# A change to a kernel

A Trainium2 kernel in Tile. Each change is traced through the code before it is run; then its result is given, and at the end why.

## The inputs

From the reference program:

~~~python
D_MODEL = 1024
BATCH = 1
SEQ = 2048
DEPTH = 1
N_META = 16
MIX_WIDTH = D_MODEL
POOL_WIDTH = MIX_WIDTH // 2
POOL_WINDOWS = (2, 4, 8, 16)
POOL_GROUPS = len(POOL_WINDOWS)
POOL_GROUP_DIM = POOL_WIDTH // POOL_GROUPS
ATTN_WIDTH = MIX_WIDTH - POOL_WIDTH
N_HEADS = 4
V_DIM = ATTN_WIDTH // N_HEADS
QK_DIM = V_DIM // 2
QK_COLS = N_HEADS * 2 * QK_DIM
IN_COLS = POOL_WIDTH + 2 * QK_COLS + ATTN_WIDTH
D_FF = 2816
CONV_WIDTH = 3
Q_BLOCK = 128
EPS = 1e-6
kernel_name = "hymba_pool_diffattn_convglu"
_drawn_inputs = setup_inputs
def setup_inputs(seed: int = 0) -> dict:
    key = jax.random.key(seed)
    ks = jax.random.split(key, 20)
    f32 = jnp.float32
    nrm = lambda k, shape, s: (jax.random.normal(k, shape, f32) * s)
    Dp = DEPTH
    return {
        "x": nrm(ks[0], (BATCH, SEQ, D_MODEL), 1.0),
        "meta_tokens": nrm(ks[1], (N_META, D_MODEL), 1.0),
        "norm_mix_g": 1.0 + nrm(ks[2], (Dp, D_MODEL), 0.02),
        "w_in": nrm(ks[3], (Dp, D_MODEL, IN_COLS), D_MODEL ** -0.5),
        "w_pool": nrm(ks[4], (Dp, POOL_GROUPS, POOL_GROUP_DIM, POOL_GROUP_DIM), POOL_GROUP_DIM ** -0.5),
        "b_pool": nrm(ks[5], (Dp, POOL_GROUPS, POOL_GROUP_DIM), 0.02),
        "pool_scale": 1.0 + nrm(ks[6], (Dp, POOL_WIDTH), 0.05),
        "q_norm_g": 1.0 + nrm(ks[7], (Dp, QK_DIM), 0.02),
        "k_norm_g": 1.0 + nrm(ks[8], (Dp, QK_DIM), 0.02),
        "lambda_q1": nrm(ks[9], (Dp, QK_DIM), 0.1),
        "lambda_k1": nrm(ks[10], (Dp, QK_DIM), 0.1),
        "lambda_q2": nrm(ks[11], (Dp, QK_DIM), 0.1),
        "lambda_k2": nrm(ks[12], (Dp, QK_DIM), 0.1),
        "subln_g": 1.0 + nrm(ks[13], (Dp, V_DIM), 0.02),
        "w_out": nrm(ks[14], (Dp, MIX_WIDTH, D_MODEL), MIX_WIDTH ** -0.5),
        "norm_ffn_g": 1.0 + nrm(ks[15], (Dp, D_MODEL), 0.02),
        "w_up": nrm(ks[16], (Dp, D_MODEL, 2 * D_FF), D_MODEL ** -0.5),
        "conv_w": nrm(ks[17], (Dp, CONV_WIDTH, 2 * D_FF), 0.3) + jnp.array([0.0, 0.0, 1.0], f32)[None, :, None],
        "conv_b": nrm(ks[18], (Dp, 2 * D_FF), 0.02),
        "w_down": nrm(ks[19], (Dp, D_FF, D_MODEL), D_FF ** -0.5),
    }
def setup_inputs(seed=0):
    import zlib
    import numpy as np
    out = dict(_drawn_inputs(seed))
    spreads = {}
    factors = {'b_pool': 4.328,
     'q_norm_g': 5.251,
     'k_norm_g': 5.686,
     'lambda_q1': 7.69,
     'lambda_k1': 8.0,
     'subln_g': 5.651,
     'norm_ffn_g': 3.887,
     'conv_b': 4.372,
     'pool_scale': 4.313,
     'lambda_q2': 8.0,
     'lambda_k2': 8.0}
    for name, (base, spread) in spreads.items():
        noise = np.random.default_rng([zlib.crc32(name.encode()), seed]).standard_normal(out[name].shape)
        drawn = base * np.exp(spread * noise) if base else spread * noise
        out[name] = __import__('jax').numpy.asarray(drawn.astype(out[name].dtype))
    for name, factor in factors.items():
        out[name] = (out[name] * factor).astype(out[name].dtype)
    return out
~~~

## The kernel

This version passes the check below. Parts that the changes do not touch are left out, as marked.

~~~python
from contextlib import ExitStack
import concourse.bass as bass
import concourse.tile as tile
from concourse import mybir
from concourse.masks import make_identity
from concourse._compat import with_exitstack
F32 = mybir.dt.float32
F32R = mybir.dt.float32r
BF16 = mybir.dt.bfloat16
AF = mybir.ActivationFunctionType
ALU = mybir.AluOpType
AX = mybir.AxisListType
PSUM = bass.MemoryType.PSUM
P = 128
D = 1024
KC = D // P
NX = 2048
NM = 16
L = NX + NM
NB = NX // P
H = 4
DH = 64
FF = 2816
NF = FF // P
EPS = 1e-6
WINDOWS = (2, 4, 8, 16)
LAM_INIT = 0.2
# ... lines 28 to 35 stand in the diff
    tc: tile.TileContext,
    x, meta, norm_mix_g, w_in, w_pool, b_pool, pool_scale, q_norm_g, k_norm_g,
    lq1, lk1, lq2, lk2, subln_g, w_out, norm_ffn_g, w_up, conv_w, conv_b, w_down, out,
):
    nc = tc.nc
    nc.scalar.preload_act_table_set("natural_log_exp_and_others")
    x2 = x[0]
    out2 = out[0]
# ... lines 44 to 51 stand in the diff
    make_identity(nc, ident)
    ident_bf = const.tile([P, P], BF16, name="ident_bf")
    nc.vector.tensor_copy(ident_bf, ident)
    mask_f = const.tile([P, P], F32, name="mask_f")
    nc.gpsimd.memset(mask_f, 0.0)
    nc.gpsimd.affine_select(
        out=mask_f, in_=mask_f, pattern=[[-1, P]], compare_op=ALU.is_ge,
        fill=NEG, base=0, channel_multiplier=1,
    )
    mask_bf = const.tile([P, P], BF16, name="mask_bf")
    nc.vector.tensor_copy(mask_bf, mask_f)
# ... lines 63 to 71 left out
    nc.vector.tensor_scalar(qgain, qgain, DH ** -0.5, None, ALU.mult)
    sub_g = const.tile([P, 1], F32, name="sub_g")
    nc.sync.dma_start(sub_g, subln_g.rearrange("o d -> d o"))
    nc.vector.tensor_scalar(sub_g, sub_g, 1.0 - LAM_INIT, None, ALU.mult)
    bp = const.tile([P, 4], F32, name="bp")
    nc.sync.dma_start(bp, b_pool[0].rearrange("g p -> p g"))
    psc = const.tile([P, 4], F32, name="psc")
    nc.sync.dma_start(psc, pool_scale[0].rearrange("(g p) -> p g", p=P))
    lamv = const.tile([P, 4, DH], F32, name="lamv")
    for i, t in enumerate((lq1, lk1, lq2, lk2)):
        nc.sync.dma_start(lamv[:, i, :], t[0].partition_broadcast(P))
    lamp = const.tile([P, 2, DH], F32, name="lamp")
    nc.vector.tensor_tensor(lamp, lamv[:, 0::2, :], lamv[:, 1::2, :], ALU.mult)
    lams = const.tile([P, 2], F32, name="lams")
    nc.vector.tensor_reduce(lams, lamp, AX.X, ALU.add)
# ... lines 87 to 89 left out
    nc.vector.tensor_tensor(lamrow[:, 1:2], lams[:, 1:2], lams[:, 0:1], ALU.subtract)
    nc.vector.tensor_scalar(lamrow[:, 1:2], lamrow[:, 1:2], LAM_INIT, None, ALU.subtract)
    def rsqrt_small(pool, ms, shape, tag):
# ... lines 93 to 99 left out
        nc.vector.scalar_tensor_tensor(t, y, -0.5, y, ALU.mult, ALU.mult)
        nc.vector.tensor_tensor(t, t, ms, ALU.mult)
        nc.vector.scalar_tensor_tensor(r, t, 1.5, y, ALU.add, ALU.mult)
        return r
    def rms_rows(pool, h, T, tag):
        ss = pool.tile([P, 1], F32, name=f"{tag}_ss")[:T]
        junk = pool.tile([P, D], BF16, name=f"{tag}_junk", bufs=1)[:T]
        nc.scalar.activation(junk, h, AF.Square, accum_out=ss)
        nc.vector.tensor_scalar(ss, ss, 1.0 / D, EPS, ALU.mult, ALU.add)
        return rsqrt_small(pool, ss, [P, 1], tag)
    def split(src, hi, lo):
        nc.scalar.copy(hi, src)
        nc.vector.tensor_tensor(lo, src, hi.bitcast(F32), ALU.subtract)
    def transpose_split(ps_pool, n, T, hi, lo):
        for half in range(2):
            pt = ps_pool.tile([P, 4, P], F32, name="pt")
            for j in range(4):
                kc = half * 4 + j
                nc.tensor.transpose(pt[:, j, :T], n[:T, kc * P:(kc + 1) * P], ident[:T, :T])
            split(pt[:, :, :T], hi[:, half * 4:half * 4 + 4, :T], lo[:, half * 4:half * 4 + 4, :T])
    def mm3(ps, pairs):
        n = len(pairs)
        for i, (a_hi, a_lo, b_hi, b_lo) in enumerate(pairs):
            nc.tensor.matmul(ps, a_hi, b_hi, start=(i == 0), stop=False)
            nc.tensor.matmul(ps, a_hi, b_lo, start=False, stop=False)
            nc.tensor.matmul(ps, a_lo, b_hi, start=False, stop=(i == n - 1))
    LEFT = dict(side="left", reuse_waits="tile")
    RIGHT = dict(side="right", reuse_waits="tile")
    kv = [tc.alloc_tile_pool(name="kv0", bufs=1, **RIGHT), None]
    wip = tc.alloc_tile_pool(name="wip", bufs=1, **RIGHT)
    inp = tc.alloc_tile_pool(name="inp", bufs=2, **RIGHT)
    nrm = tc.alloc_tile_pool(name="nrm", bufs=2, **RIGHT)
    sml = ctx.enter_context(tc.tile_pool(name="sml", bufs=3, **LEFT))
    def load_w(h):
        whi, wlo = [], []
        src = w_in[0, :, 512:2048].rearrange("k (a c) -> k a c", a=3)[:, :, h * P:(h + 1) * P]
        for kc in range(KC):
            raw = wip.tile([P, 3 * P], F32, name="wraw", bufs=2)
            hi = wip.tile([P, 3 * P], F32R, name=f"whi{kc}")
            lo = wip.tile([P, 3 * P], F32R, name=f"wlo{kc}")
            nc.sync.dma_start(raw.rearrange("p (a c) -> p a c", a=3), src[kc * P:(kc + 1) * P])
            split(raw, hi, lo)
            whi.append(hi)
            wlo.append(lo)
        return whi, wlo
    def block(b):
        return (NM, 0) if b < 0 else (P, NM + b * P)
    def norm_block(b, ptr, g_row):
        T, pos = block(b)
        h = nrm.tile([P, D], F32, name="h", bufs=3)
        nc.sync.dma_start(h[:T], meta if b < 0 else x2[b * P:(b + 1) * P, :])
        r = rms_rows(nrm, h[:T], T, "n1")
        n = nrm.tile([P, D], F32, name="n")
        nc.vector.scalar_tensor_tensor(n[:T], h[:T], r, g_row[:T], ALU.mult, ALU.mult)
        if b % 2:
            nT = inp.tile([P, 2, KC, P], F32R, name="nT")
        else:
            nT = nrm.tile([P, 2, KC, P], F32R, name="nTa")
        transpose_split(ptr, n, T, nT[:, 0], nT[:, 1])
        nc.sync.dma_start(
            nT_d[:, :, :, pos:pos + T].rearrange("a k p t -> p (a k) t"),
            nT[:, :, :, :T].rearrange("p a k t -> p (a k) t").bitcast(F32))
        return nT
    def qkv_block(h, b, nT, whi, wlo, ppm, ptr):
        T, pos = block(b)
        ps = ppm.tile([P, 512], F32, name="pm")
        mm3(ps[:T, :3 * P], [(nT[:, 0, kc, :T], nT[:, 1, kc, :T], whi[kc], wlo[kc]) for kc in range(KC)])
        sq = inp.tile([P, 2 * P], F32, name="sq", bufs=1)
        nc.scalar.activation(sq[:T], ps[:T, :2 * P], AF.Square)
        ss = sml.tile([P, 4], F32, name="ssq")[:T]
        nc.vector.tensor_reduce(ss, sq[:T].rearrange("p (a d) -> p a d", d=DH), AX.X, ALU.add)
        nc.vector.tensor_scalar(ss, ss, 1.0 / DH, EPS, ALU.mult, ALU.add)
        vt = inp.tile([P, 2, P], F32R, name="vt")
        split(ps[:T, 2 * P:3 * P], vt[:T, 0], vt[:T, 1])
        nc.sync.dma_start(v_d[h][pos:pos + T], vt[:T].bitcast(F32))
        r2 = rsqrt_small(sml, ss, [P, 4], "qk")
        qn = inp.tile([P, 2 * P], F32, name="qn")
        nc.vector.tensor_tensor(
            qn[:T].rearrange("p (a d) -> p a d", d=DH),
            ps[:T, :2 * P].rearrange("p (a d) -> p a d", d=DH),
            r2.unsqueeze(2).broadcast_to([T, 4, DH]),
            ALU.mult,
        )
        return qn
    def qk_store(h, b, qn, ptr):
        T, pos = block(b)
        pt = ptr.tile([P, 4, P], F32, name="pt")
        qT = inp.tile([P, 2, 2, P], F32R, name="qT")
        for g, gain in enumerate((qgain, kgain)):
            nc.tensor.transpose(pt[:, g, :T], qn[:T, g * P:(g + 1) * P], ident[:T, :T])
            nc.scalar.activation(qT[:, 0, g, :T], pt[:, g, :T], AF.Copy, scale=gain)
            nc.vector.scalar_tensor_tensor(
                qT[:, 1, g, :T], pt[:, g, :T], gain, qT[:, 0, g, :T].bitcast(F32),
                ALU.mult, ALU.subtract,
            )
        nc.sync.dma_start(
            qk_d[h][:, :, :, pos:pos + T].rearrange("a s p t -> p (a s) t"),
            qT[:, :, :, :T].rearrange("p a s t -> p (a s) t").bitcast(F32),
        )
    def alloc_kv(h):
        pool = kv[h % 2]
        ks = pool.tile([P, 2, L], F32R, name=f"ks{h % 2}")
        vs = pool.tile([P, NB, 2, P], F32R, name=f"vs{h % 2}")
        vm = pool.tile([NM, 2, P], F32R, name=f"vm{h % 2}")
        return ks, vs, vm
    def load_kv(h, part, tiles):
        ks, vs, vm = tiles
        t0, t1 = (0 if part == 0 else NM + part * 512), NM + (part + 1) * 512
        for a in range(2):
            nc.sync.dma_start(
                ks[a * DH:(a + 1) * DH, :, t0:t1].bitcast(F32),
                qk_d[h][a, 1, :, t0:t1].rearrange("(c d) t -> d c t", c=2),
            )
        if part == 0:
            nc.sync.dma_start(vm.bitcast(F32), v_d[h][0:NM])
# ... lines 215 to 223 stand in the diff
        nc.sync.dma_start(g_row, norm_mix_g[0].partition_broadcast(P))
# ... lines 225 to 298 stand in the diff
            if b + 2 < NB:
                nTs.append(norm_block(b + 2, ptr, g_row))
            un = u_block(b, nT)
            if last is not None:
                qk_store(0, *last, ptr)
            if b % 4 == 0 and b > 0:
# ... lines 305 to 338 stand in the diff
        o = ap.tile([P, QP], F32, name="o")[:, :N]
        nc.scalar.copy(o, o_ps)
        sq = ap.tile([P, QP], F32, name="osq", bufs=1)[:, :N]
        nc.scalar.activation(sq, o, AF.Square)
        ms = ptr.tile([P, 512], F32, name="pt")[:, :N]
        nc.tensor.matmul(ms, ones_m, sq, start=True, stop=True)
        y = ap.tile([P, QP], F32, name="oy", bufs=1)[:, :N]
        t = ap.tile([P, QP], F32, name="osq", bufs=1)[:, :N]
        nc.scalar.activation(y, ms, AF.Ln, bias=eps_t)
        nc.scalar.activation(y, y, AF.Exp, scale=-0.5)
        nc.gpsimd.tensor_tensor(t, y, y, ALU.mult)
        nc.vector.scalar_tensor_tensor(t, ms, EPS, t, ALU.add, ALU.mult)
        nc.gpsimd.tensor_scalar(t, t, -0.5, 1.5, ALU.mult, ALU.add)
        nc.gpsimd.tensor_tensor(y, y, t, ALU.mult)
        nc.vector.scalar_tensor_tensor(o, o, sub_g, y, ALU.mult, ALU.mult)
        oh = ap.tile([P, 2, QP], F32R, name="oh")
        nc.scalar.copy(oh[:, 0, :N], o)
        nc.gpsimd.tensor_tensor(oh[:, 1, :N], o, oh[:, 0, :N].bitcast(F32), ALU.subtract)
        for dst, sl in stores:
            nc.sync.dma_start(dst, oh[:, :, sl].bitcast(F32))
    def load_q(h, n):
        qs = ap.tile([P, 2, 2, QP], F32R, name="qs")
        p0 = NM + n * QP
        for r in range(2):
            for a in range(2):
                nc.sync.dma_start(
                    qs[r * DH:(r + 1) * DH, :, a, :].bitcast(F32),
                    qk_d[h][a, 0, :, p0:p0 + QP].rearrange("(c d) t -> d c t", c=2),
                )
        return qs
    def scores(qs, n, ks, res):
        for ib in range(2):
# ... lines 371 to 376 left out
            pt = [ap.tile([P, L], F32, name="p1", bufs=P1_BUFS), ap.tile([P, L], F32, name="p2", bufs=P2_BUFS)]
            for c in range(2):
                for ch in range(npc):
                    k0, k1 = cuts[ch:ch + 2]
                    s_ps = pps.tile([P, 512], F32, name="s_ps")
                    src = s_ps[:, :k1 - k0]
                    diag = ch == npc - 1
                    for a in range(2):
                        nc.tensor.matmul(
                            src, qs[:, c, a, ib * P:(ib + 1) * P], ks[:, c, k0:k1],
                            start=(a == 0), stop=(a == 1 and not diag))
                    if diag:
                        nc.tensor.matmul(
                            s_ps[:, k1 - k0 - P:k1 - k0], ident_bf, mask_bf, start=False, stop=True)
                    nc.vector.tensor_reduce(nm[:, c, ch:ch + 1], src, AX.X, ALU.max, negate=True)
                    nc.scalar.activation(
                        pt[c][:, k0:k1], src, AF.Exp, bias=nm[:, c, ch:ch + 1],
                        accum_out=ls[:, c, ch:ch + 1])
                    yield 0.85e-3 * (k1 - k0)
            rr = sml.tile([P, 2], F32, name="rr")
            if npc == 1:
                nc.vector.reciprocal(rr, ls[:, :, 0])
                nc.vector.tensor_tensor(rr, rr, lamrow, ALU.mult)
                fac = rr.unsqueeze(2)
            else:
# ... lines 402 to 404 left out
                nc.vector.tensor_tensor(
                    fac, mn.unsqueeze(2).broadcast_to([P, 2, npc]), nm, ALU.subtract)
                nc.scalar.activation(fac, fac, AF.Exp)
                nc.vector.tensor_tensor(ls, fac, ls, ALU.mult)
                nc.vector.tensor_reduce(rr, ls, AX.X, ALU.add)
                nc.vector.reciprocal(rr, rr)
                nc.vector.tensor_tensor(rr, rr, lamrow, ALU.mult)
                nc.vector.tensor_tensor(fac, fac, rr.unsqueeze(2).broadcast_to([P, 2, npc]), ALU.mult)
            for ch in range(npc):
                k0, k1 = cuts[ch:ch + 2]
                a1 = pt[0][:, k0:k1]
                nc.scalar.activation(a1, a1, AF.Copy, scale=fac[:, 0, ch:ch + 1])
                nc.vector.scalar_tensor_tensor(
                    a1, pt[1][:, k0:k1], fac[:, 1, ch:ch + 1], a1, ALU.mult, ALU.add)
            res.append(pt[0])
    def values(h, n, a, vs, vm):
        o_ps = ppo.tile([P, 512], F32, name="o_ps")[:, :QP]
        def pv(vhi, vlo, at, q0, first, last):
            dst = o_ps[:, q0:]
            nc.tensor.matmul(dst, vhi, at[0], start=first, stop=False)
            nc.tensor.matmul(dst, vhi, at[1], start=False, stop=False)
            nc.tensor.matmul(dst, vlo, at[0], start=False, stop=last)
        pt = ptr.tile([P, 512], F32, name="pt")
        for ib in range(2):
            nc.tensor.transpose(pt[:NM, ib * P:(ib + 1) * P], a[ib][:, 0:NM], ident)
# ... lines 430 to 435 stand in the diff
            for jj in range(2):
                j = 2 * m + jj
                for ib in range(2):
                    if j > 2 * n + ib:
                        continue
                    off = jj * QP + (ib if m < n or jj == 0 else 0) * P
                    nc.tensor.transpose(
# ... lines 443 to 458 stand in the diff
    HEAD = sum(SC) + sum(VL)
    def weave(first, first_total, second, second_total):
        done_a = done_b = 0.0
        a_live = b_live = True
        while a_live or b_live:
            if a_live and (not b_live or done_a <= done_b):
                w = next(first, None)
                a_live = w is not None
                done_a += (w or 0) / first_total
            else:
                w = next(second, None)
                b_live = w is not None
                done_b += (w or 0) / second_total
            if w is not None:
                yield w
    carry = []
    def attend(h, ks, vs, vm):
        qs = load_q(h, 0)
        for n in range(NP):
# ... lines 478 to 480 left out
            if carry:
                va, tot = carry.pop()
                yield from weave(sc, SC[n], va, tot)
            else:
                yield from sc
            carry.append((values(h, n, a, vs, vm), VL[n]))
            qs = nxt
            if n == 0:
                yield None
    def project(h, out):
        whi, wlo = wcur
        tiles = alloc_kv(h)
        last = None
        for b in range(-1, NB):
            T, pos = block(b)
            nT = inp.tile([P, 2, KC, P], F32R, name="nT")
            nc.sync.dma_start(
                nT[:, :, :, :T].rearrange("p a k t -> p (a k) t").bitcast(F32),
                nT_d[:, :, :, pos:pos + T].rearrange("a k p t -> p (a k) t"))
            qn = qkv_block(h, b, nT, whi, wlo, ppm, ptr)
            if last is not None:
                qk_store(h, *last, ptr)
# ... lines 503 to 505 left out
            yield 1
        qk_store(h, *last, ptr)
        load_kv(h, 3, tiles)
        out.append(tiles)
        if h + 1 < H:
            out.append(load_w(h + 1))
    def meta_queries(op):
# ... lines 513 to 515 left out
        for h in range(H):
            nc.sync.dma_start(vm_all[:, :, h, :].bitcast(F32), v_d[h][0:NM])
            for r in range(2):
                rows = slice(r * DH, (r + 1) * DH)
# ... lines 520 to 525 left out
        sm_ps = pps.tile([P, 512], F32, name="s_ps")
# ... lines 527 to 532 left out
        nc.vector.tensor_tensor(
            s8v, sm_ps[:NM, 0:128].rearrange("p (a t) -> p a t", t=NM),
            mask_f[:NM, 0:NM].unsqueeze(1).broadcast_to([NM, 8, NM]), ALU.add)
        sm_m = op.tile([NM, 8], F32, name="sm_m", bufs=1)
        nc.vector.tensor_reduce(sm_m, s8v, AX.X, ALU.max)
        nc.vector.tensor_tensor(s8v, s8v, sm_m.unsqueeze(2).broadcast_to([NM, 8, NM]), ALU.subtract)
        nc.scalar.activation(s8v, s8v, AF.Exp)
        nc.vector.tensor_reduce(sm_m, s8v, AX.X, ALU.add)
        nc.vector.reciprocal(sm_m, sm_m)
        nc.vector.tensor_tensor(
            sm_m.rearrange("p (h c) -> p h c", c=2), sm_m.rearrange("p (h c) -> p h c", c=2),
            lamrow[:NM].unsqueeze(1).broadcast_to([NM, H, 2]), ALU.mult)
        nc.vector.tensor_tensor(s8v, s8v, sm_m.unsqueeze(2).broadcast_to([NM, 8, NM]), ALU.mult)
        am = op.tile([NM, H, NM], F32, name="am", bufs=1)
        s8p = s8v.rearrange("p (h c) t -> p h c t", c=2)
        nc.vector.tensor_tensor(am, s8p[:, :, 0], s8p[:, :, 1], ALU.add)
        pt = ptr.tile([P, 512], F32, name="pt")
        for h in range(H):
            nc.tensor.transpose(pt[:NM, h * NM:(h + 1) * NM], am[:, h], ident[:NM, :NM])
        amh = op.tile([NM, 2, H, NM], F32R, name="amh", bufs=1)
        split(pt[:NM, 0:H * NM].rearrange("p (h t) -> p h t", t=NM), amh[:, 0], amh[:, 1])
        om_ps = ptr.tile([P, 512], F32, name="pt")
        for h in range(H):
            mm3(om_ps[:, h * NM:(h + 1) * NM], [
# ... lines 557 to 563 stand in the diff
        done_m = done_s = 0.0
        live = side is not None
        for w in main:
            done_m += (w or 0) / main_total
            while live and done_s * lead <= done_m:
                w = next(side, None)
                live = w is not None
                done_s += (w or 0) / side_total
        while live:
            live = next(side, None) is not None
    cur = kv0
    for h in range(H):
        if h < H - 1:
            nxt = []
            drive(attend(h, *cur), HEAD, project(h + 1, nxt), NB + 1, LEAD)
            cur = nxt[0]
            wcur = nxt[-1]
        else:
            main = attend(h, *cur)
            while next(main) is not None:
                pass
# ... lines 585 to 611 stand in the diff
    NBK = 3
    TB = 342
    NIN = NBK * TB + 2
    TOK = 1024
# ... lines 616 to 627 stand in the diff
            raw, w_up[0, :, ch * P:(ch + 1) * P].rearrange("(k p) f -> p k f", p=P))
        wh = uwp.tile([P, KC, P], F32R, name="uwh")
# ... lines 630 to 655 stand in the diff
            nc.vector.scalar_tensor_tensor(xt[:T], xt[:T], r, g_row[:T], ALU.mult, ALU.mult)
# ... lines 657 to 678 stand in the diff
            tc.tile_pool(name="fs", bufs=1, **RIGHT) as sp, \
            tc.tile_pool(name="fg", bufs=3, **RIGHT) as gp, \
            tc.tile_pool(name="fpu", bufs=2, space=PSUM, reuse_waits="tile") as ppu, \
            tc.tile_pool(name="fpd", bufs=2, space=PSUM, reuse_waits="tile") as ppd:
        craw = cp.tile([2 * NF, 4, P], F32, name="craw")
        for t in range(3):
            nc.sync.dma_start(craw[:, t, :], conv_w[0, t].rearrange("(c p) -> c p", p=P))
        nc.sync.dma_start(craw[:, 3, :], conv_b[0].rearrange("(c p) -> c p", p=P))
        cw = cp.tile([P, 4, 2 * NF], F32, name="cw")
        pt = ppd.tile([P, 512], F32, name="pd")
        for t in range(4):
# ... lines 690 to 696 stand in the diff
            def up(j):
                cc = []
                for part in range(2):
                    ch = part * NF + j
                    wh, wl = up0.pop(0) if up0 else load_up(ch)
                    ps = ppu.tile([P, NBK, 512], F32, name="pu")
                    for kc in range(KC):
# ... lines 704 to 710 stand in the diff
                    nc.scalar.activation(
                        c, ps[:, :, 2:TB + 2], AF.Identity, bias=cw[:, 3, ch:ch + 1], scale=cw[:, 2, ch:ch + 1])
                    for t in (1, 0):
                        nc.vector.scalar_tensor_tensor(
                            c, ps[:, :, t:TB + t], cw[:, t, ch:ch + 1], c, ALU.mult, ALU.add)
                    cc.append(c)
                nc.scalar.activation(cc[0], cc[0], AF.Silu)
                nc.vector.tensor_tensor(cc[0], cc[0], cc[1], ALU.mult)
                g = gp.tile([P, 2, NBK, TB], F32R, name="g")
                split(cc[0], g[:, 0], g[:, 1])
                raw = wp.tile([P, D], F32, name="draw")
                nc.sync.dma_start(raw, w_down[0, j * P:(j + 1) * P, :])
                dh = wp.tile([P, D], F32R, name="dwh", bufs=3)
# ... lines 724 to 730 stand in the diff
                        cs = slice(hf * 512, (hf + 1) * 512)
# ... lines 732 to 745 stand in the diff
        'lambda_q1', 'lambda_k1', 'lambda_q2', 'lambda_k2', 'subln_g', 'w_out', 'norm_ffn_g',
        'w_up', 'conv_w', 'conv_b', 'w_down']
_OUTS = [((1, 2048, 1024), 'float32')]
def kernel(**inputs):
    import numpy as _np
    import concourse.bacc as _bacc
    import concourse.tile as _tile
    from concourse import mybir as _mybir
    from concourse.bass_utils import run_bass_kernel_spmd as _run
    nc = _bacc.Bacc("TRN2", target_bir_lowering=False, num_devices=1)
    arrays, args = {}, []
    for name in _INS:
        a = _np.ascontiguousarray(inputs[name])
        arrays[f"in_{name}_dram"] = a
        args.append(nc.dram_tensor(f"in_{name}_dram", a.shape, _mybir.dt.from_np(a.dtype), kind="ExternalInput").ap())
    for i, (shape, dtype) in enumerate(_OUTS):
        dt = _mybir.dt.from_np(_np.dtype(dtype))
        args.append(nc.dram_tensor(f"out_{i}_dram", shape, dt, kind="ExternalOutput").ap())
# ... lines 764 to 767 left out
~~~

## The check

Each version is built for the chip and then run in the instruction-level simulator with its race detector on. The run must end, and the outputs must be finite and agree with the reference within bounds. A version can fail by a data race, a semaphore race, a deadlock, NaN or inf, wrong values, a read of memory that it has not written, or a refusal by the build. The simulator fills memory that was never written with NaN and refuses most reads of bytes that still belong to an earlier tile. Tile gives a tile its slot at its first write; tiles of one tag take their slots in the order in which the code first writes them, while other ready work may be reordered; a deadlock over slots is found when the kernel is built.

## Change 1, to the kernel above

~~~diff
--- before.py
+++ after.py
@@ -28,8 +28,11 @@
 NEG = -1.0e30
 P1_BUFS = 4
 P2_BUFS = 2
-AT_BUFS = 2
+AT_BUFS = 3
+PV_LAG = 1
 LEAD = 0.85
+LEAD3 = 0.9
+GROUPS = (0, 1, 2, 3)
 @with_exitstack
 def layer_kernel(
     ctx: ExitStack,
@@ -44,8 +47,9 @@
     nT_d = tc.dram_tile([2, KC, P, L], F32, name="nT_d")
     qk_d = [tc.dram_tile([2, 2, P, L], F32, name=f"qk_d{h}") for h in range(H)]
     v_d = [tc.dram_tile([L, 2, P], F32, name=f"v_d{h}") for h in range(H)]
-    mix_d = tc.dram_tile([2, KC, P, L], F32, name="mix_d")
-    n2_d = tc.dram_tile([2, KC, P, L], F32, name="n2_d")
+    mix_d = tc.dram_tile([2, 2, 4, P, L], F32, name="mix_d")
+    n2_d = tc.dram_tile([KC, P, L], F32, name="n2_d")
+    h1_d = tc.dram_tile([L, D], F32, name="h1_d")
     h2_d = tc.dram_tile([NX, D], F32, name="h2_d")
     const = ctx.enter_context(tc.tile_pool(name="const", bufs=1))
     ident = const.tile([P, P], F32, name="ident")
@@ -215,9 +219,72 @@
         nc.sync.dma_start(
             vs[:, 4 * part:4 * part + 4].bitcast(F32),
             v_d[h][NM + part * 512:t1].rearrange("(b p) a e -> p b a e", p=P))
+    class Mixer:
+        def __init__(self, pool, groups, width, eng):
+            self.pool, self.groups, self.width, self.G = pool, groups, NM + width, len(groups)
+            self.eng = eng
+            n, g0 = self.G, groups[0]
+            self.whi, self.wlo = [], []
+            for kc in range(KC):
+                raw = pool.tile([P, n * P], F32, name="uraw")
+                nc.sync.dma_start(raw, w_in[0, kc * P:(kc + 1) * P, g0 * P:(g0 + n) * P])
+                hi = pool.tile([P, n * P], F32R, name=f"uhi{kc}", bufs=1)
+                lo = pool.tile([P, n * P], F32R, name=f"ulo{kc}", bufs=1)
+                split(raw, hi, lo)
+                self.whi.append(hi)
+                self.wlo.append(lo)
+            praw = pool.tile([P, n, P], F32, name="praw", bufs=1)
+            nc.sync.dma_start(praw, w_pool[0, g0:g0 + n].rearrange("g c d -> c g d"))
+            self.phi = pool.tile([P, n, P], F32R, name="phi", bufs=1)
+            self.plo = pool.tile([P, n, P], F32R, name="plo", bufs=1)
+            split(praw, self.phi, self.plo)
+            self.cnt = pool.tile([P, n, NM], F32, name="cnt", bufs=1)
+            for t in range(NM):
+                nc.gpsimd.memset(self.cnt[:, :, t:t + 1], 1.0 / (t + 1))
+            for i, g in enumerate(groups):
+                nc.gpsimd.memset(self.cnt[:, i, WINDOWS[g] - 1:], 1.0 / WINDOWS[g])
+        def next_tile(self, prev, end):
+            uT = self.pool.tile([P, self.G, self.width], F32, name="uT")
+            if prev is None:
+                nc.gpsimd.memset(uT[:, :, 0:NM], 0.0)
+            else:
+                nc.gpsimd.tensor_copy(uT[:, :, 0:NM], prev[:, :, end - NM:end])
+            return uT
+        def pool_block(self, first, i, uT, n, p0, ppm):
+            g = self.groups[i]
+            w = WINDOWS[g]
+            end = NM + n
+            s = uT[:, i]
+            step = 1
+            while step < w:
+                s2 = self.pool.tile([P, self.width], F32, name="ps")
+                self.eng.tensor_tensor(
+                    s2[:, 2 * step - 1:end], s[:, 2 * step - 1:end], s[:, step - 1:end - step], ALU.add)
+                s = s2
+                step *= 2
+            yield
+            d = self.pool.tile([P, self.width], F32, name="pd")
+            nc.vector.scalar_tensor_tensor(
+                d[:, NM:end], s[:, NM:end], 1.0 / w, uT[:, i, NM:end], ALU.mult, ALU.subtract)
+            if first:
+                nc.vector.tensor_tensor(d[:, NM:2 * NM], s[:, NM:2 * NM], self.cnt[:, i], ALU.mult)
+                nc.vector.tensor_tensor(d[:, NM:2 * NM], d[:, NM:2 * NM], uT[:, i, NM:2 * NM], ALU.subtract)
+            dhl = self.pool.tile([P, 2, self.width], F32R, name="pdhl")
+            nc.scalar.copy(dhl[:, 0, NM:end], d[:, NM:end])
+            self.eng.tensor_tensor(dhl[:, 1, NM:end], d[:, NM:end], dhl[:, 0, NM:end].bitcast(F32), ALU.subtract)
+            yield
+            ps = ppm.tile([P, 512], F32, name="pm")[:, :n]
+            mm3(ps, [(self.phi[:, i], self.plo[:, i], dhl[:, 0, NM:end], dhl[:, 1, NM:end])])
+            y = self.pool.tile([P, self.width], F32, name="py")[:, :n]
+            nc.vector.tensor_scalar(y, ps, bp[:, g:g + 1], psc[:, g:g + 1], ALU.add, ALU.mult)
+            yh = self.pool.tile([P, 2, self.width], F32R, name="pyh")[:, :, :n]
+            nc.scalar.copy(yh[:, 0], y)
+            yield
+            self.eng.tensor_tensor(yh[:, 1], y, yh[:, 0].bitcast(F32), ALU.subtract)
+            nc.sync.dma_start(
+                mix_d[0, :, g, :, p0:p0 + n].rearrange("a p t -> p a t"), yh.bitcast(F32))
     upl = tc.alloc_tile_pool(name="upl", bufs=2, **RIGHT)
     GT = 2 * P
-    GW = NM + NM + GT
     with tc.tile_pool(name="apm", bufs=4, space=PSUM, reuse_waits="tile") as ppm, \
             tc.tile_pool(name="aptr", bufs=4, space=PSUM, reuse_waits="tile") as ptr:
         g_row = nrm.tile([P, D], F32, name="g_row", bufs=1)
@@ -225,74 +292,31 @@
         nTs = [norm_block(-1, ptr, g_row)]
         wcur = load_w(0)
         nTs.append(norm_block(0, ptr, g_row))
-        uhi, ulo = [], []
-        for kc in range(KC):
-            raw = upl.tile([P, 512], F32, name="uraw")
-            nc.sync.dma_start(raw, w_in[0, kc * P:(kc + 1) * P, 0:512])
-            hi = upl.tile([P, 512], F32R, name=f"uhi{kc}", bufs=1)
-            lo = upl.tile([P, 512], F32R, name=f"ulo{kc}", bufs=1)
-            split(raw, hi, lo)
-            uhi.append(hi)
-            ulo.append(lo)
-        praw = upl.tile([P, 4, P], F32, name="praw", bufs=1)
-        nc.sync.dma_start(praw, w_pool[0].rearrange("g c d -> c g d"))
-        phi = upl.tile([P, 4, P], F32R, name="phi", bufs=1)
-        plo = upl.tile([P, 4, P], F32R, name="plo", bufs=1)
-        split(praw, phi, plo)
-        cnt = upl.tile([P, 4, NM], F32, name="cnt", bufs=1)
-        for t in range(NM):
-            nc.vector.memset(cnt[:, :, t:t + 1], 1.0 / (t + 1))
-        for g, w in enumerate(WINDOWS):
-            nc.vector.memset(cnt[:, g, w - 1:], 1.0 / w)
+        mixer = Mixer(upl, GROUPS, NM + GT, nc.vector)
+        NA = len(GROUPS)
         def u_block(b, nT):
             T, pos = block(b)
-            ps = ppm.tile([P, 512], F32, name="pm")
-            mm3(ps[:T], [(nT[:, 0, kc, :T], nT[:, 1, kc, :T], uhi[kc], ulo[kc]) for kc in range(KC)])
-            un = upl.tile([P, 512], F32, name="un")
+            ps = ppm.tile([P, 512], F32, name="pm")[:, :NA * P]
+            mm3(ps[:T], [
+                (nT[:, 0, kc, :T], nT[:, 1, kc, :T], mixer.whi[kc], mixer.wlo[kc]) for kc in range(KC)])
+            un = upl.tile([P, NA * P], F32, name="un")
             nc.scalar.copy(un[:T], ps[:T])
             return un
         def u_transpose(b, un, uT):
             T, pos = block(b)
-            pt = ptr.tile([P, 4, P], F32, name="pt")
-            for g in range(4):
+            pt = ptr.tile([P, 4, P], F32, name="pt")[:, :NA]
+            for g in range(NA):
                 nc.tensor.transpose(pt[:, g, :T], un[:T, g * P:(g + 1) * P], ident[:T, :T])
-            off = NM if b < 0 else 2 * NM + (b % 2) * P
+            off = NM if b < 0 else NM + (NM if b < 2 else 0) + (b % 2) * P
             nc.scalar.copy(uT[:, :, off:off + T], pt[:, :, :T])
-        def mix(first, g, uT):
-            w = WINDOWS[g]
-            c0 = NM if first else 2 * NM
-            s = uT[:, g]
-            lo = c0 - NM
-            step = 1
-            while step < w:
-                s2 = upl.tile([P, GW], F32, name="ps")
-                nc.vector.tensor_tensor(
-                    s2[:, lo + 2 * step - 1:], s[:, lo + 2 * step - 1:], s[:, lo + step - 1:GW - step], ALU.add)
-                s = s2
-                step *= 2
-            d = upl.tile([P, GW], F32, name="pd", bufs=1)
-            nc.vector.scalar_tensor_tensor(
-                d[:, c0:], s[:, c0:], 1.0 / w, uT[:, g, c0:], ALU.mult, ALU.subtract)
-            if first:
-                nc.vector.tensor_tensor(d[:, NM:2 * NM], s[:, NM:2 * NM], cnt[:, g], ALU.mult)
-                nc.vector.tensor_tensor(d[:, NM:2 * NM], d[:, NM:2 * NM], uT[:, g, NM:2 * NM], ALU.subtract)
-            dhl = upl.tile([P, 2, GW], F32R, name="pdhl")
-            split(d[:, c0:], dhl[:, 0, c0:], dhl[:, 1, c0:])
-            return dhl
-        def finish(first, g, p0, dhl):
-            c0 = NM if first else 2 * NM
-            ps = ppm.tile([P, 512], F32, name="pm")[:, :GW - c0]
-            mm3(ps, [(phi[:, g], plo[:, g], dhl[:, 0, c0:], dhl[:, 1, c0:])])
-            y = upl.tile([P, GW], F32, name="py", bufs=1)[:, c0:]
-            nc.vector.tensor_scalar(y, ps, bp[:, g:g + 1], psc[:, g:g + 1], ALU.add, ALU.mult)
-            yh = upl.tile([P, 2, GW], F32R, name="pyh")[:, :, c0:]
-            split(y, yh[:, 0], yh[:, 1])
-            nc.sync.dma_start(
-                mix_d[:, g, :, p0:p0 + GW - c0].rearrange("a p t -> p a t"), yh.bitcast(F32))
         kv0 = alloc_kv(0)
         last = None
         uT = None
         todo = []
+        def advance(n):
+            for t in todo[:n]:
+                if next(t, 0) == 0:
+                    todo.remove(t)
         for b in range(-1, NB):
             nT = nTs.pop(0)
             qn = qkv_block(0, b, nT, *wcur, ppm, ptr)
@@ -305,34 +329,26 @@
                 load_kv(0, b // 4 - 1, kv0)
             last = (b, qn)
             if b < 0 or (b % 2 == 0 and b > 0):
-                prev, uT = uT, upl.tile([P, 4, GW], F32, name="uT")
-                if prev is None:
-                    nc.vector.memset(uT[:, :, 0:NM], 0.0)
-                else:
-                    nc.vector.tensor_copy(uT[:, :, NM:2 * NM], prev[:, :, GT + NM:])
-            for _ in range(2):
-                if todo:
-                    todo.pop(0)()
+                uT = mixer.next_tile(uT, NM + GT + (NM if b == 2 else 0))
+            advance(2)
             u_transpose(b, un, uT)
             if b >= 0 and b % 2 == 1:
                 first = b == 1
                 p0 = 0 if first else NM + (b - 1) * P
-                for g in range(4):
-                    def work(first=first, g=g, p0=p0, uT=uT):
-                        finish(first, g, p0, mix(first, g, uT))
-                    todo.append(work)
+                for i in range(NA):
+                    todo.append(mixer.pool_block(first, i, uT, GT + (NM if first else 0), p0, ppm))
         qk_store(0, *last, ptr)
         load_kv(0, 3, kv0)
-        for work in todo:
-            work()
+        while todo:
+            advance(2)
         wcur = load_w(1)
     upl.release()
     nrm.release()
     kv[1] = tc.alloc_tile_pool(name="kv1", bufs=1, **LEFT)
     ap = tc.alloc_tile_pool(name="ap", bufs=2, **LEFT)
-    pps = tc.alloc_tile_pool(name="aps", bufs=3, space=PSUM, reuse_waits="tile")
     ptr = tc.alloc_tile_pool(name="aptr2", bufs=2, space=PSUM, reuse_waits="tile")
     ppm = tc.alloc_tile_pool(name="apm2", bufs=2, space=PSUM, reuse_waits="tile")
+    pps = tc.alloc_tile_pool(name="aps", bufs=3, space=PSUM, reuse_waits="tile")
     ppo = tc.alloc_tile_pool(name="apo", bufs=1, space=PSUM, reuse_waits="tile")
     QP = 2 * P
     def subln(o_ps, N, stores):
@@ -430,6 +446,14 @@
         atm = ap.tile([P, 2, 512], F32R, name="at", bufs=AT_BUFS)[:NM, :, :QP]
         split(pt[:NM, :QP], atm[:, 0], atm[:, 1])
         pv(vm[:, 0], vm[:, 1], (atm[:, 0], atm[:, 1]), 0, True, False)
+        late = []
+        def products(m, at):
+            for jj in range(2):
+                j = 2 * m + jj
+                q0 = 0 if m < n or jj == 0 else P
+                sl = slice(jj * QP, (jj + 1) * QP - q0)
+                pv(vs[:, j, 0], vs[:, j, 1], (at[:, 0, sl], at[:, 1, sl]), q0, False,
+                   m == n and jj == 1)
         for m in range(n + 1):
             pt = ptr.tile([P, 512], F32, name="pt")
             width = 512 if m < n else 3 * P
@@ -443,16 +467,15 @@
                         pt[:, off:off + P], a[ib][:, NM + j * P:NM + (j + 1) * P], ident)
             at = ap.tile([P, 2, 512], F32R, name="at", bufs=AT_BUFS)
             split(pt[:, :width], at[:, 0, :width], at[:, 1, :width])
-            for jj in range(2):
-                j = 2 * m + jj
-                q0 = 0 if m < n or jj == 0 else P
-                sl = slice(jj * QP, (jj + 1) * QP - q0)
-                pv(vs[:, j, 0], vs[:, j, 1], (at[:, 0, sl], at[:, 1, sl]), q0, False,
-                   m == n and jj == 1)
+            late.append((m, at))
+            if len(late) > PV_LAG:
+                products(*late.pop(0))
             yield 1.1
+        for m, at in late:
+            products(m, at)
         p0 = NM + n * QP
         subln(o_ps, QP, [
-            (mix_d[:, 4 + h, :, p0:p0 + QP].rearrange("a p t -> p a t"), slice(0, QP))])
+            (mix_d[1, :, h, :, p0:p0 + QP].rearrange("a p t -> p a t"), slice(0, QP))])
     NP = NB // 2
     SC = [0.85e-3 * sum(2 * (NM + P * (2 * n + ib + 1)) for ib in range(2)) for n in range(NP)]
     VL = [1.1 * (n + 1) for n in range(NP)]
@@ -557,7 +580,7 @@
                 (vm_all[:, 0, h], vm_all[:, 1, h], amh[:, 0, h], amh[:, 1, h])
             ])
         subln(om_ps[:, :H * NM], H * NM, [
-            (mix_d[:, 4 + h, :, 0:NM].rearrange("a p t -> p a t"), slice(h * NM, (h + 1) * NM))
+            (mix_d[1, :, h, :, 0:NM].rearrange("a p t -> p a t"), slice(h * NM, (h + 1) * NM))
             for h in range(H)
         ])
     def drive(main, main_total, side, side_total, lead):
@@ -585,27 +608,50 @@
             inp.release()
             wip.release()
             kv[0].release()
+            mqp = tc.alloc_tile_pool(name="mqp", bufs=1, **RIGHT)
+            meta_queries(mqp)
+            mqp.release()
             owp = tc.alloc_tile_pool(name="owp", bufs=1, **RIGHT)
-            usp = tc.alloc_tile_pool(name="usp", bufs=1, **RIGHT)
-            meta_queries(usp)
+            osp = tc.alloc_tile_pool(name="osp", bufs=2, **RIGHT)
             ohi = [owp.tile([P, D], F32R, name=f"ohi{kc}") for kc in range(KC)]
             olo = [owp.tile([P, D], F32R, name=f"olo{kc}") for kc in range(KC)]
-            def out_weights():
-                for kc in range(KC):
-                    for hf in range(2):
-                        cs = slice(hf * 512, (hf + 1) * 512)
-                        raw = usp.tile([P, 512], F32, name="oraw", bufs=2)
-                        nc.sync.dma_start(raw, w_out[0, kc * P:(kc + 1) * P, cs])
-                        split(raw, ohi[kc][:, cs], olo[kc][:, cs])
-                        yield 1
-            drive(main, HEAD, out_weights(), 2 * KC, 1.0)
+            def out_weights(kc):
+                for hf in range(2):
+                    cs = slice(hf * 512, (hf + 1) * 512)
+                    raw = osp.tile([P, 512], F32, name="oraw")
+                    nc.sync.dma_start(raw, w_out[0, kc * P:(kc + 1) * P, cs])
+                    split(raw, ohi[kc][:, cs], olo[kc][:, cs])
+            def out_half(b, k0, base):
+                T, pos = block(b)
+                mt = osp.tile([P, 2, 4, P], F32R, name="mt")
+                nc.sync.dma_start(
+                    mt[:, :, :, :T].rearrange("p a k t -> p (a k) t").bitcast(F32),
+                    mix_d[k0 // 4, :, :, :, pos:pos + T].rearrange("a k p t -> p (a k) t"))
+                xt = osp.tile([P, D], F32, name="xt", bufs=3)
+                nc.sync.dma_start(xt[:T], base)
+                for hf in range(2):
+                    cs = slice(hf * 512, (hf + 1) * 512)
+                    ps = ppm.tile([P, 512], F32, name="pm")[:T]
+                    mm3(ps, [
+                        (mt[:, 0, k, :T], mt[:, 1, k, :T], ohi[k0 + k][:, cs], olo[k0 + k][:, cs])
+                        for k in range(4)])
+                    nc.vector.tensor_tensor(xt[:T, cs], ps, xt[:T, cs], ALU.add)
+                return xt
+            def out_first():
+                for kc in range(4):
+                    out_weights(kc)
+                for b in range(-1, NB):
+                    T, pos = block(b)
+                    xt = out_half(b, 0, meta if b < 0 else x2[b * P:(b + 1) * P, :])
+                    nc.sync.dma_start(h1_d[pos:pos + T, :], xt[:T])
+                    if b >= NB - 8 and b % 2 == 0:
+                        out_weights(4 + (b - NB + 8) // 2)
+                    yield 1
+            drive(main, HEAD, out_first(), NB + 1, LEAD3)
     for va, _ in carry:
         for _ in va:
             pass
-    usp.release()
     ppo.release()
-    ppm.release()
-    ptr.release()
     pps.release()
     ap.release()
     kv[1].release()
@@ -616,12 +662,6 @@
     GD = 2
     fnp = tc.alloc_tile_pool(name="fnp", bufs=1, **LEFT)
     uwp = tc.alloc_tile_pool(name="uwp", bufs=2, **LEFT)
-    def load_n2(half, kc):
-        c0 = NM - 4 + half * TOK
-        nT = fnp.tile([P, 2, NIN], F32R, name=f"fnT{kc}")
-        nc.sync.dma_start(
-            nT.bitcast(F32), n2_d[:, kc, :, c0:c0 + NIN].rearrange("a p t -> p a t"))
-        return nT
     def load_up(ch):
         raw = uwp.tile([P, KC, P], F32, name="uraw")
         nc.sync.dma_start(
@@ -630,26 +670,13 @@
         wl = uwp.tile([P, KC, P], F32R, name="uwl")
         split(raw, wh, wl)
         return wh, wl
-    with tc.tile_pool(name="os", bufs=2, **LEFT) as sp, \
-            tc.tile_pool(name="opt", bufs=4, space=PSUM, reuse_waits="tile") as ptr, \
-            tc.tile_pool(name="opm", bufs=4, space=PSUM, reuse_waits="tile") as ppm:
+    fnT = [fnp.tile([P, 2, 4, NIN], F32R, name=f"fnT{q}") for q in range(2)]
+    with tc.tile_pool(name="os", bufs=2, **LEFT) as sp:
         g_row = sp.tile([P, D], F32, name="g2_row", bufs=1)
         nc.sync.dma_start(g_row, norm_ffn_g[0].partition_broadcast(P))
         def out_block(b):
             T, pos = block(b)
-            mt = sp.tile([P, 2, KC, P], F32R, name="mt")
-            nc.sync.dma_start(
-                mt[:, :, :, :T].rearrange("p a k t -> p (a k) t").bitcast(F32),
-                mix_d[:, :, :, pos:pos + T].rearrange("a k p t -> p (a k) t"))
-            xt = sp.tile([P, D], F32, name="xt", bufs=3)
-            nc.sync.dma_start(xt[:T], meta if b < 0 else x2[b * P:(b + 1) * P, :])
-            for hf in range(2):
-                cs = slice(hf * 512, (hf + 1) * 512)
-                ps = ppm.tile([P, 512], F32, name="opm")[:T]
-                mm3(ps, [
-                    (mt[:, 0, kc, :T], mt[:, 1, kc, :T], ohi[kc][:, cs], olo[kc][:, cs]) for kc in range(KC)
-                ])
-                nc.vector.tensor_tensor(xt[:T, cs], ps, xt[:T, cs], ALU.add)
+            xt = out_half(b, 4, h1_d[pos:pos + T, :])
             if b >= 0:
                 nc.sync.dma_start(h2_d[b * P:(b + 1) * P, :], xt)
             r = rms_rows(sml, xt[:T], T, "n2")
@@ -657,22 +684,33 @@
             return xt
         def out_finish(b, n):
             T, pos = block(b)
-            nT = sp.tile([P, 2, KC, P], F32R, name="n2T", bufs=1)
-            transpose_split(ptr, n, T, nT[:, 0], nT[:, 1])
-            nc.sync.dma_start(
-                n2_d[:, :, :, pos:pos + T].rearrange("a k p t -> p (a k) t"),
-                nT[:, :, :, :T].rearrange("p a k t -> p (a k) t").bitcast(F32))
+            if b >= 7:
+                n2T = sp.tile([P, KC, P], F32, name="n2T")
+            for q in range(2):
+                pt = ptr.tile([P, 512], F32, name="pt").rearrange("p (j t) -> p j t", t=P)
+                for j in range(4):
+                    kc = q * 4 + j
+                    nc.tensor.transpose(pt[:, j, :T], n[:T, kc * P:(kc + 1) * P], ident[:T, :T])
+                if b < 8:
+                    t0 = max(0, pos - (NM - 4))
+                    src = pt[:, :, T - 4:T] if b < 0 else pt
+                    cols = slice(t0, t0 + (4 if b < 0 else T))
+                    split(src, fnT[q][:, 0, :, cols], fnT[q][:, 1, :, cols])
+                if b >= 7:
+                    nc.scalar.copy(n2T[:, q * 4:q * 4 + 4], pt)
+            if b >= 7:
+                nc.sync.dma_start(n2_d[:, :, pos:pos + T].rearrange("k p t -> p k t"), n2T)
         last = None
-        nT0 = []
         for b in range(-1, NB):
             n = out_block(b)
             if last is not None:
                 out_finish(*last)
             last = (b, n)
-            if b >= 8:
-                nT0.append(load_n2(0, b - 8))
         out_finish(*last)
         up0 = [load_up(0), load_up(NF)]
+    ppm.release()
+    ptr.release()
+    osp.release()
     owp.release()
     with tc.tile_pool(name="fc", bufs=1, **RIGHT) as cp, \
             tc.tile_pool(name="fw", bufs=2, **RIGHT) as wp, \
@@ -690,7 +728,13 @@
             nc.tensor.transpose(pt[:, t * P:t * P + 2 * NF], craw[:, t, :], ident[:2 * NF, :2 * NF])
         nc.vector.tensor_copy(cw, pt.rearrange("p (t c) -> p t c", t=4)[:, :, :2 * NF])
         for half in range(2):
-            nT = nT0 if half == 0 else [load_n2(1, kc) for kc in range(KC)]
+            if half == 1:
+                fnT = [fnp.tile([P, 2, 4, NIN], F32R, name=f"fnT{q}") for q in range(2)]
+                c0 = NM - 4 + TOK
+                for kc in range(KC):
+                    raw = cp.tile([P, NIN], F32, name="nraw", bufs=2)
+                    nc.sync.dma_start(raw, n2_d[kc, :, c0:c0 + NIN])
+                    split(raw, fnT[kc // 4][:, 0, kc % 4], fnT[kc // 4][:, 1, kc % 4])
             acc = [cp.tile([P, D], F32, name=f"acc{b}") for b in range(8)]
             for b in range(8):
                 nc.sync.dma_start(acc[b], h2_d[half * TOK + b * P:half * TOK + (b + 1) * P, :])
@@ -704,7 +748,7 @@
                         for wt, a in ((wh, 0), (wh, 1), (wl, 0)):
                             for bk in range(NBK):
                                 nc.tensor.matmul(
-                                    ps[:, bk, :TB + 2], wt[:, kc], nT[kc][:, a, bk * TB:bk * TB + TB + 2],
+                                    ps[:, bk, :TB + 2], wt[:, kc], fnT[kc // 4][:, a, kc % 4, bk * TB:bk * TB + TB + 2],
                                     start=(kc == 0 and a == 0 and wt is wh),
                                     stop=(kc == KC - 1 and wt is wl))
                     c = sp.tile([P, NBK, TB], F32, name=f"c{part}", bufs=2)
@@ -724,7 +768,7 @@
                 dl = wp.tile([P, D], F32R, name="dwl", bufs=3)
                 split(raw, dh, dl)
                 return g.rearrange("p a b t -> p a (b t)"), dh, dl
-            def down(grp):
+            def down(grp, end=False):
                 for b in range(8):
                     tk = slice(2 + b * P, 2 + (b + 1) * P)
                     for hf in range(2):
@@ -732,14 +776,19 @@
                         ps = ppd.tile([P, 512], F32, name="pd")
                         mm3(ps, [(g[:, 0, tk], g[:, 1, tk], dh[:, cs], dl[:, cs]) for g, dh, dl in grp])
                         nc.vector.tensor_tensor(acc[b][:, cs], ps, acc[b][:, cs], ALU.add)
+                        if end:
+                            r0 = half * TOK + b * P
+                            nc.sync.dma_start(out2[r0:r0 + P, cs], acc[b][:, cs])
             grp = []
             for j in range(NF):
                 grp.append(up(j))
-                if len(grp) == GD:
-                    down(grp)
-                    grp = []
-            for b in range(8):
-                nc.sync.dma_start(out2[half * TOK + b * P:half * TOK + (b + 1) * P, :], acc[b])
+                if len(grp) == 2 and j < 2:
+                    down(grp[:1])
+                    grp = grp[1:]
+                if len(grp) == GD + 1:
+                    down(grp[:GD])
+                    grp = grp[GD:]
+            down(grp, True)
     uwp.release()
     fnp.release()
 _INS = ['x', 'meta_tokens', 'norm_mix_g', 'w_in', 'w_pool', 'b_pool', 'pool_scale', 'q_norm_g', 'k_norm_g',
~~~

### Trace

1. Hunks in order.
- Constants: `AT_BUFS` 2 to 3; `PV_LAG`, `LEAD3` and `GROUPS` are new.
- DRAM: `mix_d` is re-shaped, `n2_d` drops to one copy, `h1_d` is new.
- `Mixer`: weights in `upl`; `pool_block` is a generator with three yields. Tags `uT`, `ps`, `pd`, `pdhl`, `py`, `pyh` all take the pool default of 2.
- Head-0 loop: `todo` now holds generators, stepped by `advance(2)`.
- PSUM pool order: `ptr`, `ppm`, `pps`, `ppo`.
- `values`: products lag one step. The `mix_d` stores are re-indexed.
- Output projection: `out_first`/`out_half` through `h1_d`; `meta_queries` moves to `mqp`.
- Normalisation: `fnT` is filled on chip, and `n2_d` only from block 7.
- FFN: `nraw` tiles, `down` lags, stores move into `down`.

2. `mix_d`: is each half read as written? Pool groups write `mix_d[0, :, g, :, p0:p0+n]`, heads write `mix_d[1, :, h, ...]`, and `out_half` reads `mix_d[k0 // 4, ...]` with k0 = 0 or 4. Both agree. `h1_d` rows `pos:pos+T` are written in `out_first` before the second pass reads them under the same name.

3. Pool indices. Block -1 creates T0: zeros in 0:16, meta at 16:32. Blocks 0 and 1 fill 32:160 and 160:288, with n = 272 and end = 288. Block 2 copies 272:288 and fills 16:144; block 3 fills 144:272. Block 4 uses end = 272 and copies 256:272. Widths and history are right.

4. How fast does `todo` drain? Each odd block appends four generators. Each generator needs four `next` calls: three yields, then the return gives 0 and removes it. A yield gives None, and `None == 0` is false. `advance(2)` runs once per block on the first two entries, so a pair of generators takes four calls.

The first useful call is at b = 2, and call c falls in block c+1. Pair 0 uses calls 1-4, pair 1 calls 5-8, pair 2 calls 9-12, pair 3 calls 13-16. Only 14 calls fall inside the loop, ending at b = 15. Two pairs arrive every two blocks, against two calls, so the backlog grows.

5. Does the backlog only delay work, or does it hold slots? `uT` has two slots. T0 comes at b = -1, T1 at b = 2, T2 at b = 4, T3 at b = 6, T4 at b = 8. T2 takes T0's slot, which is free after pair 1's `d` is computed (stage 2). Those lines are written at b = 7, later in the code than T2. They read only T0, `cnt` and the `ps` and `pd` tags, so the scheduler may bring them forward. `pd` is freed by pair 0's `pdhl` writes, which have slots of their own. T2 gets through.

6. T3 needs T1 free, so it needs pair 3's `d`. That needs `pd` slots, freed when pair 2 writes `pdhl`. Those need pair 1's `mm3` to free `pdhl`. That matmul writes a `pm` tile at call 7, block 8, after the `pm` tiles of blocks 6-8. Can these be reached without T3? `un` for blocks 6 and 7 gets the slots of blocks 4 and 5, freed into T2. Only block 8's `pm` stays held, since `un(8)` wants `un(6)`'s slot, which waits for T3. With four `pm` slots, pair 1's tiles still fit. The two `pt` tiles waiting to be copied into T3 leave two others circulating. T3 gets through.

7. T4 at b = 8 needs T2 free, whose last readers are pairs 4 and 5. Pair 5's `pd` needs pair 4's `pdhl` written; both `pdhl` slots belong to pair 3 until its `mm3(ps, [(self.phi[:, i], ...)])`. That is pair 3's third call, call 15, which lies in `while todo: advance(2)`, after the loop. Its `pm` tiles therefore follow the `pm` tiles of every block up to 15.

Can the loop reach block 15 without T4? `u_transpose(8)` and `(9)` copy into T4, so `un(8)` and `un(9)` keep the two `un` slots. Then `nc.scalar.copy(un[:T], ps[:T])` for blocks 10, 11, 12 and 13 has no destination. Each leaves its `pm` tile occupied, and `ppm` has `bufs=4`. By block 14 no `pm` slot is left for `qkv_block`, and pair 3's `pm` cannot come ahead of it within the tag.

The cycle closes: T4 waits for T2; T2 for pair 5's `d`; that for pair 4's `pdhl`; that for pair 3's matmul; that for `pm` tiles which wait for `un` slots; those wait for T4. Reordering ready work cannot break it.

8. The remaining places. PSUM in attention is 2+2+3+1 = 8 banks, and in the FFN 2×3+2 = 8 once `ppm` and `ptr` are released. `fnT` columns: block -1 writes 0:4, block 0 writes 4:132, block 7 writes 900:1028, so NIN = 1028 is covered. The second half reads `n2_d` from 1036, inside block 7's 912:1040. `down` takes [0], [1,2], ..., [19,20], [21]; three `g` slots suffice.

9. FFN space in bytes: `fnp` 65792, `uwp` 24576, `fc` 2048+704+8224+32768 = 43744, `fw` 32768, `fs` 16416, `fg` 24624, together 207920. The printed large `const` tiles add 3072 and `n2_junk` in `sml` 2048, giving 213040 before the small tiles. The Trainium skill's SBUF page gives about 208 KiB usable, 212992 bytes. `nraw` therefore appears to overrun slightly. That figure is approximate, and some const and `sml` tiles are left out.

10. Weighing. The slot cycle in step 7 holds on every schedule, sits in the first phase and rests on printed lines. The space excess in step 9 is a narrow second candidate, and a builder that places pools before scheduling would report it first. The forecast is a deadlock over `uT`, `un`, `pdhl` and `pm` slots when the kernel is built.

Verdict before the run: it deadlocks (chance of passing: 4 in 100).

### Result

The version was refused by the build.

~~~text
ValueError: Not enough space for pool "fg" with 24.09375 kb per partition, max_allocated=0 in MemoryType.SB. There was 21.28125 kb per partition left
  Pool allocated at kernel.py:718
  line 814, in kernel: layer_kernel(tc, *args)
~~~

## Trying a fix

Step 9 found it: `fg` needs 24.09375 KiB, 21.28125 remain, 2880 bytes short. Change 1 set it off with `nraw`, two padded 4128-byte slots; one suffices. Placement precedes scheduling, so step 7's cycle still stands: `advance(2)` must run four times per block to match two finished generators.

~~~diff
--- before.py
+++ after.py
@@ -331,5 +331,6 @@
             if b < 0 or (b % 2 == 0 and b > 0):
                 uT = mixer.next_tile(uT, NM + GT + (NM if b == 2 else 0))
-            advance(2)
+            for _ in range(4):
+                advance(2)
             u_transpose(b, un, uT)
             if b >= 0 and b % 2 == 1:
@@ -733,5 +734,5 @@
                 c0 = NM - 4 + TOK
                 for kc in range(KC):
-                    raw = cp.tile([P, NIN], F32, name="nraw", bufs=2)
+                    raw = cp.tile([P, NIN], F32, name="nraw")
                     nc.sync.dma_start(raw, n2_d[kc, :, c0:c0 + NIN])
                     split(raw, fnT[kc // 4][:, 0, kc % 4], fnT[kc // 4][:, 1, kc % 4])
~~~

One `nraw` slot frees 4128 bytes, leaving 1248 after `fg`. Four rounds finish two generators per block, so T0's readers all stand before block 4 asks for its slot, and later tiles follow suit. A remaining risk is `ps`: the second generator's chain needs the slot that the first frees at `d`, written a round later; that `d` is ready and may be brought forward. Values in the re-indexed output path are the other risk. Chance of passing: 80 in 100.

The patched version passed the check.

The patched version passed in the simulator, not on a chip. The second hunk cures the overrun, giving up the overlap of one `nraw` load with the previous split; one `draw` slot would also free enough, 4,096 bytes. "step 7's cycle still stands" and "must run four times" are unproven: `nc.tensor.transpose(pt[:, g, :T], un[...` frees `un`, and `pt` waits for T4. No run tested the `nraw` hunk alone, so it is not known whether the `advance` hunk was needed.

## Why change 1 failed

The rule that decides the case comes from the message: SBUF pools that are open together must fit the partition.

Before the change there was no `nraw`. The second half loaded `n2_d` straight into eight `fnT` tiles, which took the same 65,792 bytes as the two new ones, and the other FFN pools kept their tiles. The earlier kernel therefore had 5,376 bytes to spare.

On a chip. The build refuses this version, so no program exists and nothing reaches a chip.

The trace in hindsight. Step 10 went wrong. Step 9 had found that `nraw` "appears to overrun slightly", yet step 10 ranked that below the slot cycle and left the order conditional: "a builder that places pools before scheduling would report it first". Tile schedules while its context is exited, and the message, raised inside `layer_kernel(tc, *args)` for the pool allocated at line 718, shows that the lack of space was met before that.

Step 9's items do add to 207,920 and 213,040, but without the padding of SBUF tiles. The `nraw`, `c0`/`c1` and `g` slots add 32, 96 and 48 bytes, so the sum is at least 213,216 before the small tiles. Comparing the pools with the earlier kernel would have shown `nraw` as the only growth there.

Step 7's cycle over `uT`, `un`, `pdhl` and `pm` was called certain; the build stopped before it could be tested. One link of it, which step 6 uses too, is false: `un` is read only by `nc.tensor.transpose(pt[:, g, :T], un[:T, ...], ...)`, so `un(8)` and `un(9)` are free once transposed, and it is their `pt` tiles, of four slots, that wait for T4. Whether a cycle closes through `pt` instead was not tested. The patched version built, so it has no such cycle, but it also steps the generators faster, with `advance(2)` four times per block, and so does not show that this version had none.

To carry over. When a change adds a staging tile to a pool that is open together with nearly full ones, add up the slots with their padding and compare the growth with the space left. Rank a shortage of space ahead of a suspected slot deadlock, because pools are placed before scheduling.
